# A change to a kernel

A Trainium2 kernel in raw Bass. Each change is traced through the code before it is run; then its result is given, and at the end why.

## The inputs

From the reference program:

~~~python
D_MODEL = 1024
BATCH = 1
SEQ = 1024
DEPTH = 2
EPS = 1e-6
D_ATT = D_MODEL // 2
D_HY = D_MODEL - D_ATT
ATT_HEADS = 4
ATT_V_DIM = D_ATT // ATT_HEADS
ATT_QK_DIM = ATT_V_DIM // 2
ROPE_DIM = ATT_QK_DIM // 4
ROPE_THETA = 500000.0
Q_BLOCK = 128
HY_SHORT_CONV = 3
HY_EMB_BANDS = 16
HY_EMB_DIM = 1 + 2 * HY_EMB_BANDS
HY_FILTER_FF = 64
HY_TARGET = 1e-2
HY_FAST_DECAY = 0.3
HY_SLOW_DECAY = 1.5
HY_MIN_DECAY = math.log(HY_TARGET) / HY_SLOW_DECAY
HY_MAX_DECAY = math.log(HY_TARGET) / HY_FAST_DECAY
IN_EVEN = 3 * D_ATT + 3 * D_HY
ML_HEADS = 4
ML_V_DIM = D_MODEL // ML_HEADS
ML_QK_DIM = ML_V_DIM // 2
ML_CHUNK = 128
SHORT_CONV = 3
ML_QK_W = 2 * ML_HEADS * ML_QK_DIM
IN_ODD = ML_QK_W + 2 * D_MODEL + 4 * ML_HEADS
N_GROUPS = 4
EXPERTS_PER_GROUP = 8
N_EXPERTS = N_GROUPS * EXPERTS_PER_GROUP
TOP_K = 2
D_EXPERT = D_MODEL // 2
MOE_BLOCK = 128
N_EVEN = (DEPTH + 1) // 2
N_ODD = DEPTH // 2
kernel_name = 'hybrid_diffattn_hyena_mlstm_hmoe_encoder'
~~~

The reference program's inputs, by name, type and shape:

~~~text
x: float32 [1, 1024, 1024]
mix_norm: float32 [2, 1024]
ffn_norm: float32 [2, 1024]
ev_w_in: float32 [1, 1024, 3072]
ev_q_norm: float32 [1, 64]
ev_k_norm: float32 [1, 64]
ev_lam_q1: float32 [1, 64]
ev_lam_k1: float32 [1, 64]
ev_lam_q2: float32 [1, 64]
ev_lam_k2: float32 [1, 64]
ev_subln: float32 [1, 128]
ev_hy_conv_w: float32 [1, 3, 1536]
ev_hy_conv_b: float32 [1, 1536]
ev_hy_f_w1: float32 [1, 33, 64]
ev_hy_f_b1: float32 [1, 64]
ev_hy_f_freq: float32 [1, 64]
ev_hy_f_w2: float32 [1, 64, 64]
ev_hy_f_b2: float32 [1, 64]
ev_hy_f_w3: float32 [1, 64, 1024]
ev_hy_skip: float32 [1, 512]
ev_w_out: float32 [1, 1024, 1024]
od_w_in: float32 [1, 1024, 3088]
od_conv_w: float32 [1, 3, 1024]
od_conv_b: float32 [1, 1024]
od_gate_b: float32 [1, 16]
od_out_norm: float32 [1, 1024]
od_w_out: float32 [1, 1024, 1024]
moe_wg: float32 [2, 1024, 4]
moe_bg: float32 [2, 4]
moe_we: float32 [2, 1024, 32]
moe_be: float32 [2, 32]
moe_w1: float32 [2, 32, 1024, 512]
moe_w3: float32 [2, 32, 1024, 512]
moe_w2: float32 [2, 32, 512, 1024]
~~~

## The kernel

This version passes the check below. Parts that the changes do not touch are left out, as marked.

~~~python
from contextlib import ExitStack
import numpy as np
import concourse.bass as bass
from concourse import mybir
F32 = mybir.dt.float32
F32R = mybir.dt.float32r
I32 = mybir.dt.int32
ALU = mybir.AluOpType
ACT = mybir.ActivationFunctionType
AX = mybir.AxisListType.X
P = 128
D = 1024
T = 1024
NT = T // P
# ... lines 15 to 26 left out
MH = 4
MV = 256
MVA = MV + 1
GROWS = 36
NEG = -1e30
KSCALE = 128 ** -0.5
NG = 4
# ... lines 34 to 52 left out
def build(nc, I, out):
    ctx = ExitStack()
    with ctx:
# ... lines 56 to 68 left out
        def take(n):
            assert n <= POOL, n
            return pool[:n]
# ... lines 72 to 79 left out
        def sb(stack, name, shape, dt=F32, side=None):
            return stack.enter_context(nc.sbuf_tensor(name, shape, dt, side=side))
# ... lines 82 to 96 left out
        psum = ctx.enter_context(nc.psum_tensor("psum", [P, 8, 512], F32))
# ... lines 98 to 128 left out
        def refill(sp, first, last, done, each):
            for n in range(first, last):
                if n + RING < S_END:
                    sp.wait_ge(done, each * (n - first + 1))
# ... lines 133 to 146 left out
        def first_norm(src, gain):
            (gain_in, squared, mean_ok, root_ok, recip_ok, xn_ok, tr_lo, tr_hi, copied_lo, copied_hi) = take(10)
            x_in = pool[10:10 + NT // 2]
            with ExitStack() as st:
# ... lines 151 to 158 left out
                with nc.Block() as block:
# ... lines 160 to 188 left out
                    def _(dve):
# ... lines 190 to 197 left out
                        nc.vector.reciprocal(rs[:], sd[:]).then_inc(recip_ok, 1)
                        dve.wait_ge(recip_ok, 1)
# ... lines 200 to 224 left out
        def attention_project(q, kH, kL, v):
            (proj, qk_read, squared, summed, mean_ok, root_ok, normed, turned, qk_moved, v_copied, tab_in,
             chain, x_high, x_rest, w_high, w_rest, k_rest) = take(17)
            with ExitStack() as st:
# ... lines 229 to 241 left out
                with nc.Block() as block:
# ... lines 243 to 279 left out
                    def _(act):
                        def split_w(c):
                            chunk_wait(act, S_ATT + c)
                            for half in range(2):
                                ks = slice(4 * half, 4 * half + 4)
                                nc.scalar.copy(wH[:, c % 2, ks, :], wide(S_ATT + c)[:, ks, :]).then_inc(w_high, 1)
                        def split_x(i):
                            if i < 3 * NT:
                                if i >= 2:
                                    act.wait_ge(proj, i - 1)
                                nc.scalar.copy(xH[:, i % 2, :, :], tile(i % NT)).then_inc(x_high, 1)
# ... lines 291 to 300 left out
                        for i in range(STEPS):
# ... lines 302 to 307 left out
                            nc.scalar.activation(stat[:, 1, i % 2, :], stat[:, 0, i % 2, :], ACT.Sqrt,
                                                 scale=(64.0 if i < NT else 1.0)).then_inc(root_ok, 1)
# ... lines 310 to 314 left out
                        for j in range(NT):
                            act.wait_ge(proj, STEPS + j + 1)
                            nc.scalar.copy(v[:, j, :], psum[:, (STEPS + j) % 4, :]).then_inc(v_copied, 1)
# ... lines 318 to 394 left out
        def attention(q, kH, kL, v, o):
            (scored, max_neg, expd, comb, turned_lo, turned_hi, wt_lo, wt_hi, summed, o_copied, lam_in, lam_ok,
             chain, q_high, q_rest) = take(15)
            with ExitStack() as st:
# ... lines 399 to 401 left out
                wT = sb(st, "attn_wT", [P, 2, NT, P])
# ... lines 403 to 414 left out
                with nc.Block() as block:
# ... lines 416 to 470 left out
                    def _(pool_e):
                        for i in range(STEPS):
                            h, j = divmod(i, NT)
                            b, piece = i % 2, q[:, h, j * P:(j + 1) * P]
                            if i >= 2:
                                pool_e.wait_ge(scored, 2 * i - 2)
                            nc.gpsimd.tensor_copy(qH[:, b, :], piece).then_inc(q_high, 1)
                            pool_e.wait_ge(q_high, i + 1)
# ... lines 479 to 522 left out
                    def _(act):
# ... lines 524 to 536 left out
                        def keep(i):
                            h, j = divmod(i, NT)
                            act.wait_ge(summed, i + 1)
                            nc.scalar.activation(o[:, j, h * DV:(h + 1) * DV], psum[:, OB, (i % 2) * DV:(i % 2 + 1) * DV],
                                                 ACT.Copy, scale=r[:, i, 0:1]).then_inc(o_copied, 1)
# ... lines 542 to 558 left out
        def head_norm(name, o, heads, width, gain, post, gate, yT):
# ... lines 560 to 564 left out
            with ExitStack() as st:
# ... lines 566 to 570 left out
                with nc.Block() as block:
# ... lines 572 to 582 left out
                    def _(act):
                        def squares(j):
                            if j >= 2:
                                act.wait_ge(squared, j - 1)
                            for h in range(heads):
                                cols = slice(h * width, (h + 1) * width)
# ... lines 589 to 608 left out
                    def _(dve):
# ... lines 610 to 619 left out
                        for j in range(NT):
# ... lines 621 to 625 left out
                            for h in range(heads):
                                cols = slice(h * width, (h + 1) * width)
# ... lines 628 to 630 left out
                            ins.then_inc(scaled, 1)
                    if gate is not None:
                        @block.gpsimd
                        def _(pool_e):
                            for j in range(NT):
                                pool_e.wait_ge(scaled, j + 1)
                                pool_e.wait_ge(gate_in[j % 2], 16 * (j // 2 + 1))
# ... lines 638 to 640 left out
                    def _(pe):
                        for j in range(NT):
                            pe.wait_ge(scaled if gate is None else gated, j + 1)
# ... lines 644 to 653 left out
        def out_phase(name, yT, yL, s0, xsrc, xdst, gain):
# ... lines 655 to 657 left out
            with ExitStack() as st:
# ... lines 659 to 667 left out
                dst = xdst.rearrange("(j p) d -> p j d", p=P)
                STEPS = 2 * NT
                with nc.Block() as block:
                    @block.sync
                    def _(sp):
# ... lines 673 to 675 left out
                        for j in range(NT):
                            sp.wait_ge(added, NT + j + 1)
                            sp.dma_start(dst[:, j, :], x_all[:, j, :]).then_inc(stored, 16)
# ... lines 679 to 692 left out
                    def _(act):
                        def split_w(c):
                            chunk_wait(act, s0 + c)
                            for half in range(2):
                                ks = slice(4 * half, 4 * half + 4)
                                nc.scalar.copy(wH[:, c, ks, :], wide(s0 + c)[:, ks, :]).then_inc(w_high, 1)
                        for j in range(NT):
                            js = slice(j * P, (j + 1) * P)
                            nc.scalar.copy(yH[:, :, js], yT[:, :, js]).then_inc(y_high, 1)
# ... lines 702 to 751 left out
                    def _(dve):
# ... lines 753 to 772 left out
                        for i in range(STEPS):
# ... lines 774 to 784 left out
                            nc.vector.reciprocal(rs[:, one], sd[:, one]).then_inc(recip_ok, 1)
                            dve.wait_ge(recip_ok, j + 1)
# ... lines 787 to 797 left out
        def hyena_project(z, yT, xnH, o, gain, post, hidden, consts):
# ... lines 799 to 801 left out
            with ExitStack() as st:
# ... lines 803 to 832 left out
                with nc.Block() as block:
# ... lines 834 to 844 left out
                    def _(pe):
                        def turn(j):
                            pe.wait_ge(scaled, j + 1)
# ... lines 848 to 882 left out
                    def _(act):
# ... lines 884 to 901 left out
                        def split_w(i):
                            if i < STEPS:
# ... lines 904 to 907 left out
                                nc.scalar.copy(wH[:, i % 2, :, :], block_of(wide, i)).then_inc(w_high, 1)
                        split_w(0)
                        for n in range(4):
                            nc.scalar.copy(xnH[x_piece(n)], xnT[x_piece(n)]).then_inc(x_high, 1)
# ... lines 912 to 935 left out
                    def _(dve):
# ... lines 937 to 961 left out
                        def scale(j):
                            dve.wait_ge(root_ok, j + 1)
                            dve.wait_ge(chain, did(nc.vector.reciprocal(rs[:, j, :], sd[:, j, :])))
# ... lines 965 to 968 left out
                            ins.then_inc(scaled, 1)
# ... lines 970 to 987 left out
                        for i in range(STEPS):
# ... lines 989 to 1001 left out
                            dst = (z[:, ct, :], a, yT[:, 4 + ct, :])[c]
# ... lines 1003 to 1018 left out
        def hyena_filter(z, zT, hidden, consts, hs, hd, hinv):
# ... lines 1020 to 1023 left out
            with ExitStack() as st:
                dec = sb(st, "hy_decay", [P, 2, 512])
                both_abs = sb(st, "hy_abs", [P, 2, 2, 512])
                size = sb(st, "hy_size", [P, 2, 512])
# ... lines 1028 to 1030 left out
                with nc.Block() as block:
# ... lines 1032 to 1064 left out
                    def _(act):
# ... lines 1066 to 1071 left out
                        for n in range(NT):
# ... lines 1073 to 1079 left out
                            if n == 0:
                                act.wait_ge(sized, 1)
                                nc.scalar.activation(total[0:1, :], hs[0:1, 0, :], ACT.Abs).then_inc(patched, 1)
                            if n % 2 == 0:
                                act.wait_ge(turned, n + 1)
                                nc.scalar.copy(zT[:, n, :], psum[:, 4, :]).then_inc(moved[0], 1)
                    @block.gpsimd
                    def _(pool_e):
                        pool_e.wait_ge(patched, 1)
                        for n in range(1, NT):
                            pool_e.wait_ge(sized, n + 1)
                            if n > 1:
                                pool_e.wait_ge(gathered_up, n - 1)
                            nc.gpsimd.tensor_tensor(total[:], total[:], size[:, n % 2, :], ALU.add).then_inc(gathered_up, 1)
                    @block.vector
                    def _(dve):
# ... lines 1096 to 1118 left out
                        nc.vector.reciprocal(hinv[:], psum[:, SUM + 1, 0:HC]).then_inc(row_ok, 1)
# ... lines 1120 to 1124 left out
        def hyena_forward(z, zT, hs, hd, Z):
# ... lines 1126 to 1128 left out
            with ExitStack() as st:
# ... lines 1130 to 1140 left out
                with nc.Block() as block:
# ... lines 1142 to 1171 left out
                    def _(act):
                        def keep(r, dst, rows=slice(None)):
                            act.wait_ge(done, r + 1)
                            nc.scalar.copy(dst, psum[rows, r % 8, :]).then_inc(copied, 1)
# ... lines 1176 to 1188 left out
                    def _(dve):
# ... lines 1190 to 1196 left out
                        for kt in range(NF):
# ... lines 1198 to 1202 left out
                            for s in range(4):
                                dst = acc if s == 0 else tmp
# ... lines 1205 to 1267 left out
        def router(layer, slots, slot_gate, ctrl):
            (tab_in, logit_ok, shifted, expd, picked, placed, marked, listed, chain, moved) = take(10)
            with ExitStack() as st:
# ... lines 1271 to 1286 left out
                gi = t("gi", [P, NT, NG])
# ... lines 1288 to 1318 left out
                with nc.Block() as block:
                    @block.sync
                    def _(sp):
                        for dst, src in ((wr, I["r_w"][layer]), (br, I["r_b"][layer].partition_broadcast(P)),
                                         (cst, I["c_router"].partition_broadcast(P)), (tok, I["c_tok"])):
                            sp.dma_start(dst[:], src).then_inc(tab_in, 16)
# ... lines 1325 to 1359 left out
                    def _(dve):
# ... lines 1361 to 1366 left out
                        def cols(a, n):
# ... lines 1368 to 1462 left out
        def experts(layer, slots, slot_gate, total):
# ... lines 1464 to 1468 left out
            with ExitStack() as st:
                nm = str(layer)
# ... lines 1471 to 1490 left out
                def first(e):
# ... lines 1492 to 1508 left out
                with nc.Block() as block:
# ... lines 1510 to 1539 left out
                    def _(pool_e):
                        def fetch(b, e):
                            if not (first(e) or second(e)):
                                pool_e.wait_ge(x_hi, e - 1)
                            nc.gpsimd.tensor_copy(idx[:, b:b + 1], slots[:, bass.ds(e, 1)]).then_inc(idx_ok, 1)
                            pool_e.wait_ge(idx_ok, e + 1)
                            pool_e.sem_inc(met, 1)
# ... lines 1547 to 1551 left out
                        def give(b, e):
                            if not first(e):
                                pool_e.wait_ge(given, gave + 16 * e)
                            nc.gpsimd.tensor_copy(yidx[:, b:b + 1], slots[:, bass.ds(e, 1)]).then_inc(yidx_ok, 1)
                            pool_e.wait_ge(yidx_ok, e + 1)
                            pool_e.wait_ge(y_moved, e + 1)
                            pool_e.sem_inc(met, 1)
# ... lines 1559 to 1563 left out
                        pool_e.wait_ge(blank, 1)
# ... lines 1565 to 1575 left out
                    def _(pe):
                        def product(banks, xh, xl, b, e, c, half, ks):
# ... lines 1578 to 1580 left out
                            for o, bank in enumerate(banks):
                                cols = slice(512 * o, 512 * o + 512)
# ... lines 1583 to 1588 left out
                            for o, bank in enumerate(banks):
                                cols = slice(512 * o, 512 * o + 512)
# ... lines 1591 to 1648 left out
                    def _(act):
                        def split(b, e, c, half):
# ... lines 1651 to 1655 left out
                            nc.scalar.copy(half_of(wH, b, e, c, half), raw(e, c, half)).then_inc(w_high, 1)
                        def move_x(e):
                            for half, turned in ((0, x_lo), (1, x_hi)):
                                act.wait_ge(turned, e + 1)
                                nc.scalar.copy(xgH[:, 4 * half:4 * half + 4, :], quarter(half)).then_inc(xh_ok, 1)
                        def store_y(b, e, at_e, c):
# ... lines 1662 to 1664 left out
                            nc.scalar.activation(y[:, b, :], psum[:, 5:7, :].rearrange("p a b -> p (a b)"), ACT.Copy,
                                                 scale=slot_gate[:, bass.ds(e, 1)]).then_inc(y_moved, 1)
# ... lines 1667 to 1671 left out
                        def move_hid(e):
                            act.wait_ge(h_turned, e + 1)
                            nc.scalar.copy(hidH[:], quarter(4)).then_inc(hh_ok, 1)
# ... lines 1675 to 1744 left out
        def overflow(layer, slots, slot_gate, ctrl, total):
# ... lines 1746 to 1750 left out
            with ExitStack() as st:
                nm = str(layer)
                idx = sb(st, "oidx" + nm, [P, 1], I32)
                xg = sb(st, "oxg" + nm, [P, D])
                xgT = sb(st, "oxgT" + nm, [P, KD, P])
                act_h = sb(st, "oact_h" + nm, [P, DE])
                hid = sb(st, "ohid" + nm, [P, DE])
                hidT = sb(st, "ohidT" + nm, [P, 4, P])
                y = sb(st, "oy" + nm, [P, D])
                w = sb(st, "ow" + nm, [P, 3, 4096])
# ... lines 1761 to 1769 left out
                with nc.Block() as block:
# ... lines 1771 to 1778 left out
                    def _(pool_e):
                        nc.gpsimd.memset(xg[:], 0.0).then_inc(blank, 1)
                        pool_e.wait_ge(blank, 1)
                        def one(i):
                            nc.gpsimd.tensor_copy(idx[:], slots[:, bass.ds(i + NE, 1)]).then_inc(idx_ok, 1)
                            pool_e.wait_ge(idx_ok, i + 1)
                            pool_e.sem_inc(met, 1)
                            pool_e.indirect_dma_start(
# ... lines 1787 to 1790 left out
                            pool_e.wait_ge(ye_lo, i + 1)
                            pool_e.wait_ge(ye_hi, i + 1)
                            pool_e.sem_inc(met, 1)
                            pool_e.indirect_dma_start(
# ... lines 1795 to 1797 left out
                        run(pool_e, one)
                    @block.tensor
                    def _(pe):
                        def one(i):
# ... lines 1802 to 1814 left out
                            ins.then_inc(h_ok, 1)
# ... lines 1816 to 1831 left out
                    def _(act):
                        def one(i):
                            act.wait_ge(x_turned, i + 1)
                            nc.scalar.copy(xgT[:, 0:4, :], quarter(0)).then_inc(xt_lo, 1)
                            act.wait_ge(h_ok, i + 1)
                            nc.scalar.activation(act_h[:], psum[:, 2, :], ACT.Silu).then_inc(silu_ok, 1)
                            act.wait_ge(y_ok, i + 1)
                            nc.scalar.activation(y[:, 0:512], psum[:, 5, :], ACT.Copy,
                                                 scale=slot_gate[:, bass.ds(i + NE, 1)]).then_inc(ye_lo, 1)
# ... lines 1841 to 1856 left out
        def renorm(src, gain):
            (gain_in, squared, mean_ok, root_ok, recip_ok, xn_ok, tr_lo, tr_hi, copied_lo, copied_hi) = take(10)
            x_in = pool[10:10 + NT]
            with ExitStack() as st:
# ... lines 1861 to 1866 left out
                with nc.Block() as block:
# ... lines 1868 to 1874 left out
                    def _(act):
# ... lines 1876 to 1881 left out
                        def move(j):
                            act.wait_ge(tr_lo, j + 1)
                            nc.scalar.copy(xnT[:, 0:4, j * P:(j + 1) * P],
# ... lines 1885 to 1896 left out
                    def _(dve):
# ... lines 1898 to 1909 left out
                        for j in range(NT):
                            one = slice(j, j + 1)
                            dve.wait_ge(root_ok, j + 1)
                            nc.vector.reciprocal(rs[:, one], sd[:, one]).then_inc(recip_ok, 1)
                            if j + 1 < NT:
                                mean(j + 1)
                            dve.wait_ge(recip_ok, j + 1)
# ... lines 1917 to 1937 left out
        def moe(layer, total):
            with ExitStack() as m:
                nm = str(layer)
                slots = sb(m, "slots" + nm, [P, NBLKP], I32)
                slot_gate = sb(m, "slot_gate" + nm, [P, NBLKP])
                ctrl = sb(m, "ctrl" + nm, [P, 17], I32)
# ... lines 1944 to 1947 left out
        def ml_project_qk(qkT, G, xnH):
            (proj, padded, convolved, silued, weights_in, edges, evac, chain, x_high, x_rest, w_high, w_rest,
             gate_high, gate_rest) = take(14)
            with ExitStack() as st:
# ... lines 1952 to 1966 left out
                with nc.Block() as block:
# ... lines 1968 to 1998 left out
                    def _(act):
                        def split_w(i):
                            if i < CONV:
# ... lines 2002 to 2005 left out
                                nc.scalar.copy(wH[:, i % 2, :, :], block_of(wide, i)).then_inc(w_high, 1)
                        def silu(i):
                            act.wait_ge(convolved, i + 1)
                            nc.scalar.activation(qkT[:, i, :], acc[:, i % 2, :], ACT.Silu).then_inc(silued, 1)
                        split_w(0)
                        for n in range(4):
                            nc.scalar.copy(xnH[x_piece(n)], xnT[x_piece(n)]).then_inc(x_high, 1)
                        split_w(1)
                        act.wait_ge(weights_in, 48)
                        nc.scalar.copy(gwH[:], gw[:]).then_inc(gate_high, 1)
                        for i in range(CONV):
# ... lines 2017 to 2019 left out
                            nc.scalar.copy(up[:, i % 2, 1:T + 1],
# ... lines 2021 to 2026 left out
                        for j in range(NT):
                            act.wait_ge(proj, CONV + j + 1)
                            nc.scalar.copy(G[:, j, :], psum[:, j, 0:4 * GROWS]).then_inc(evac, 1)
# ... lines 2030 to 2064 left out
        def ml_project_vo(vA, xnH):
            (proj, evac, staged0, staged1, edges, w_high, w_rest) = take(7)
            staged = (staged0, staged1)
            with ExitStack() as st:
                so = sb(st, "ml_sigmoid_o", [P, 2, MV])
                wH = sb(st, "w_high_vo", [P, 2, KD, MV], F32R)
                C0 = S_ML + 2
                HEADS = 2 * MH
                STEPS, O0 = HEADS * NT, MH * NT
                def columns(w, n):
                    return w(C0 + n // 2)[:, :, (n % 2) * MV:(n % 2 + 1) * MV]
                with nc.Block() as block:
# ... lines 2077 to 2080 left out
                    def _(pe):
                        for s in range(STEPS):
# ... lines 2083 to 2088 left out
                            for k in range(KD):
                                last = split_product(psum[:, s % 8, 0:MV], (xnH[:, k, js], xnL[:, k, js]),
# ... lines 2091 to 2094 left out
                    def _(act):
                        def split_w(n):
                            if n < HEADS:
# ... lines 2098 to 2101 left out
                                nc.scalar.copy(wH[:, n % 2, :, :], columns(wide, n)).then_inc(w_high, 1)
# ... lines 2103 to 2105 left out
                        for s in range(STEPS):
                            n, j = divmod(s, NT)
                            act.wait_ge(proj, s + 1)
                            bank = psum[:, s % 8, 0:MV]
                            if s < O0:
                                nc.scalar.copy(vA[:, j, n, 0:MV], bank).then_inc(evac, 1)
                            else:
# ... lines 2113 to 2117 left out
                                act.dma_start(so_d[j * P:(j + 1) * P, (n - MH) * MV:(n - MH + 1) * MV], so[:, b, :]
# ... lines 2119 to 2124 left out
                    def _(dve):
                        nc.vector.memset(vA[:, :, :, MV:MVA], 1.0).then_inc(edges, 1)
# ... lines 2127 to 2131 left out
        def ml_gates(G, cols, colb, apr, qkT, kn):
            (bias_in, rows_ok, shifted, sized, expd, logd, ready, powered, turned, moved, flipped, diag_ok,
             chain, k_turned, k_moved) = take(15)
            with ExitStack() as st:
# ... lines 2136 to 2144 left out
                with nc.Block() as block:
# ... lines 2146 to 2149 left out
                    def _(pe):
                        for gate in range(2):
                            for c in range(NT):
                                dst = psum[0:GROWS, 2 * gate + c // 4, (c % 4) * P:(c % 4 + 1) * P]
                                o = 2 * GROWS * gate
                                nc.tensor.matmul(dst, G[:, c, o:o + GROWS], ident[:], start=True, stop=False)
                                last = nc.tensor.matmul(dst, G[:, NT - 1 - c, o + GROWS:o + 2 * GROWS], flip[:],
                                                        start=False, stop=True)
                        last.then_inc(rows_ok, 1)
                        for j in range(NT):
                            if j >= 2:
                                pe.wait_ge(k_moved, j - 1)
                            for h in range(MH):
                                last = nc.tensor.transpose(psum[:, 4 + j % 2, h * P:(h + 1) * P],
                                                           qkT[:, 4 + h, j * P:(j + 1) * P], ident[:])
# ... lines 2165 to 2175 left out
                        nc.tensor.matmul(psum[:, 7, 0:160], flip[:], cols[:, :, :, 32:36],
# ... lines 2177 to 2182 left out
                    def _(act):
# ... lines 2184 to 2186 left out
                        nc.scalar.activation(KW, KW, ACT.Exp, scale=-1.0).then_inc(expd, 1)
                        act.wait_ge(expd, 1)
                        nc.scalar.activation(KW, KW, ACT.Ln, bias=1.0).then_inc(logd, 1)
                        for j in range(NT):
                            act.wait_ge(k_turned, j + 1)
                            nc.scalar.copy(kn[:, j, :], psum[:, 4 + j % 2, :]).then_inc(k_moved, 1)
# ... lines 2193 to 2195 left out
                        nc.scalar.activation(ENM, ENM, ACT.Exp, scale=-1.0).then_inc(powered, 1)
                        nc.scalar.activation(KW, KW, ACT.Exp).then_inc(powered, 1)
                    @block.vector
                    def _(dve):
# ... lines 2200 to 2224 left out
                        did(V.tensor_tensor(chunked(WI), mst[:, 0:NT].unsqueeze(2).broadcast_to([GROWS, NT, P]),
# ... lines 2226 to 2229 left out
                        V.tensor_tensor(ap[:].unsqueeze(2), mst[:, 0:NT].unsqueeze(2), last, ALU.subtract
# ... lines 2231 to 2233 left out
                        V.tensor_tensor(dg[:], ap[:].unsqueeze(2).broadcast_to([GROWS, NT, GROWS]),
                                        ident[0:GROWS, 0:GROWS].unsqueeze(1).broadcast_to([GROWS, NT, GROWS]),
                                        ALU.mult).then_inc(diag_ok, 1)
                        dve.wait_ge(turned, 1)
                        flat = cols[:].rearrange("p q c g -> p (q c g)")
                        for b in range(3):
                            n = min(14, 5 * NT - 14 * b) * GROWS
                            V.tensor_copy(flat[:, b * 14 * GROWS:b * 14 * GROWS + n], psum[:, 4 + b, 0:n]
                                          ).then_inc(moved, 1)
                        dve.wait_ge(flipped, 1)
                        dve.wait_ge(moved, 3)
                        step(V.tensor_copy(colb[:], psum[:, 7, 0:160].rearrange("p (q c h) -> p q c h", q=5, c=NT)))
                        did(V.tensor_scalar(cols[:, 1, :, :], cols[:, 1, :, :], KSCALE, None, ALU.mult))
                        did(V.tensor_scalar(colb[:, 1, :, :], colb[:, 1, :, :], KSCALE, None, ALU.mult))
                        dve.wait_ge(flipped, 2)
# ... lines 2249 to 2266 stand in the diff
                STATED = UNITS - 2 * MH
                def unit(u):
                    c, gi = divmod(u, 2 * MH)
                    d, h = divmod(gi, MH)
                    n = NT - 1 - c if d else c
                    col = (lambda q: colb[:, q, c, h:h + 1]) if d else (lambda q: cols[:, q, c, h:h + 1])
                    return c, d, h, gi, n, col
                with nc.Block() as block:
                    @block.tensor
                    def _(pe):
                        def scores(u):
                            c, d, h, gi, n, col = unit(u)
# ... lines 2279 to 2286 stand in the diff
                                pe.wait_ge(c_ok, u - 2 * MH + 1)
                                if u - 2 * MH >= 1:
                                    pe.wait_ge(t_ok, u - 2 * MH)
                                nc.tensor.matmul(psum[:, QB, 0:MVA], qkT[:, h, t], C[:, gi, :],
                                                 start=True, stop=True).then_inc(qc_ok, 1)
                        def values(u):
                            c, d, h, gi, n, col = unit(u)
                            b = u % 2
                            pe.wait_ge(scw_ok, u + 1)
                            if u >= 2:
                                pe.wait_ge(num_ok, u - 1)
                            nc.tensor.matmul(psum[:, 4 + b, 0:MVA], scw[:, b, :], vA[:, n, h, :],
                                             start=True, stop=True).then_inc(v_ok, 1)
                            if u < STATED:
                                pe.wait_ge(kw_ok, u + 1)
                                if u >= 2:
                                    pe.wait_ge(c_ok, u - 1)
                                nc.tensor.matmul(psum[:, 6 + b, 0:MVA], kw[:, b, :], vA[:, n, h, :],
                                                 start=True, stop=True).then_inc(cc_ok, 1)
                        scores(0)
                        scores(1)
                        for u in range(UNITS):
                            if u + 2 < UNITS:
                                scores(u + 2)
                            values(u)
                    @block.scalar
                    def _(act):
                        def inter(u):
                            c, d, h, gi, n, col = unit(u)
                            if c:
                                act.wait_ge(qc_ok, u - 2 * MH + 1)
                                if u - 2 * MH >= 3:
                                    act.wait_ge(num_ok, u - 2)
                                nc.scalar.activation(t1[:, u % 3, :], psum[:, QB, 0:MVA], ACT.Copy,
# ... lines 2321 to 2345 stand in the diff
                        did = Tally(chain)
                        def exponent(u):
                            c, d, h, gi, n, col = unit(u)
                            dve.wait_ge(s_ok, u + 1)
                            if u >= 2:
                                dve.wait_ge(w_ok, u - 1)
                            V.scalar_tensor_tensor(out=e0[:, u % 2, :], in0=psum[:, SB[u % 3], P:2 * P], scalar=col(0),
# ... lines 2353 to 2376 stand in the diff
                                    V.scalar_tensor_tensor(out=C[:, gi, :], in0=C[:, gi, :],
                                                           scalar=apr[:, c, 32 * d + h:32 * d + h + 1],
                                                           in1=psum[:, 6 + b, 0:MVA], op0=ALU.mult, op1=ALU.add
# ... lines 2380 to 2400 stand in the diff
                                exponent(u + 1)
                            weigh(u)
                            if u:
                                finish(u - 1)
                        finish(UNITS - 1)
                end_phase()
        first_norm(I["x"], I["mix_norm"][0, :])
        with ExitStack() as mixer:
            with ExitStack() as att:
                q = sb(att, "q_turned", [P, AH, T], side="right")
                kH = sb(att, "k_high", [P, AH, T], F32R, side="right")
                kL = sb(att, "k_rest", [P, AH, T], F32R, side="right")
                v = sb(att, "v_att", [P, NT, 512], side="right")
                attention_project(q, kH, kL, v)
                yT, yL = sb_pair(mixer, "yT", [P, KD, T])
                o = yT[:, 4:8, :].rearrange("p k t -> p (k t)").rearrange("p (j c) -> p j c", j=NT)
                attention(q, kH, kL, v, o)
            with ExitStack() as hy:
                z = sb(hy, "z", [P, HC, T])
                hinv = sb(hy, "hinv", [P, HC])
                with ExitStack() as filt:
# ... lines 2422 to 2429 left out
                    hs, hd = both[:, 0:NT, :], both[:, NT:2 * NT, :]
                    hyena_filter(z, zT, hidden, consts, hs, hd, hinv)
                Z = sb(hy, "Z", [P, 4, NF, 512])
                hyena_forward(z, zT, hs, hd, Z)
                hyena_inverse(z, zT, Z, hinv, yT)
            out_phase("0", yT, yL, S_OUT0, I["x"], xs, I["ffn_norm"][0, :])
        moe(0, xs)
        renorm(xs, I["mix_norm"][1, :])
        hs = xnT[:].rearrange("p k t -> p (k t)").rearrange("p (j c) -> p j c", j=NT)
        with ExitStack() as ml:
            qkT = sb(ml, "ml_qkT", [P, 8, T])
            G = sb(ml, "ml_G", [P, NT, 4 * GROWS])
            with ExitStack() as proj:
                xnH = sb(proj, "xn_high1", [P, KD, T], F32R, side="right")
                ml_project_qk(qkT, G, xnH)
                vA = sb(ml, "ml_v", [P, NT, MH, MVA])
                ml_project_vo(vA, xnH)
            kn = sb(ml, "ml_k", [P, NT, 512])
            cols = sb(ml, "ml_cols", [P, 5, NT, GROWS])
# ... lines 2449 to 2455 stand in the diff
            out_phase("1", yT, yL, S_OUT1, xs, out, I["ffn_norm"][1, :])
        moe(1, out)
        if phases[0] >= LAST_PHASE[0]:
            with nc.Block() as block:
                @block.sync
                def _(sp):
                    for n in range(RING):
                        sp.wait_ge(chunk_in[n], 16 * issued[n])
def constants():
    f = np.float32
    i = np.arange(P)
    c = {
        "c_ident": np.eye(P, dtype=f),
        "c_flip": np.ascontiguousarray(np.eye(P, dtype=f)[::-1]),
        "c_ones": np.ones((P, P), f),
        "c_upper": (i[:, None] < i[None, :]).astype(f),
# ... lines 2472 to 2495 left out
    cs = [tabs[0][0], tabs[1][0], tabs[0][1].copy(), tabs[1][1].copy()]
# ... lines 2497 to 2560 left out
~~~

## The check

Each version is built for the chip and then run in the instruction-level simulator with its race detector on. The run must end, and the outputs must be finite and agree with the reference within bounds. A version can fail by a data race, a semaphore race, a deadlock, NaN or inf, wrong values, a read of memory that it has not written, or a refusal by the build. The simulator fills memory that was never written with NaN and refuses most reads of bytes that still belong to an earlier tile.

## Change 1, to the kernel above

~~~diff
--- before.py
+++ after.py
@@ -2249,18 +2249,17 @@
                         did(V.tensor_copy(apr[:], psum[:, 4, 0:NT * GROWS].rearrange("p (c g) -> p c g", c=NT)))
                 end_phase()
         @phase
-        def ml_scan(qkT, kn, vA, cols, colb, apr, hs):
+        def ml_scan(qkT, kn, vA, cols, colb, apr, hs, G):
             (s_ok, qc_ok, v_ok, cc_ok, e_ok, w_ok, scw_ok, t_ok, num_ok, h_ok, c_ok, kw_ok, den_ok,
-             chain, recip_ok) = take(15)
+             chain, recip_ok, kept, scaled_ok, added_ok) = take(18)
             with ExitStack() as st:
                 C = sb(st, "ml_state", [P, 2 * MH, MVA])
-                e0 = sb(st, "ml_exponent", [P, 2, P])
-                wT = sb(st, "ml_weight", [P, 2, P])
-                scw = sb(st, "ml_scores", [P, 2, P])
-                kw = sb(st, "ml_kw", [P, 2, P])
+                small = G[:].rearrange("p j c -> p (j c)")[:, 0:8 * P].rearrange("p (n b s) -> p n b s", n=4, b=2)
+                e0, wT, scw, kw = (small[:, n] for n in range(4))
                 t1 = sb(st, "ml_inter", [P, 3, MVA])
-                num = sb(st, "ml_num", [P, 2, MVA])
-                den = sb(st, "ml_den", [P, 2, 2])
+                num = sb(st, "ml_num", [P, 4, MVA])
+                den = sb(st, "ml_den", [P, 2, 2, 2])
+                kq = sb(st, "ml_kq", [P, NT, MH, P])
                 UNITS = NT * 2 * MH
                 SB, QB = (0, 1, 3), 2
                 FIRST = UNITS // 2
@@ -2279,8 +2278,11 @@
                             b = SB[u % 3]
                             t = slice(n * P, (n + 1) * P)
                             if u >= 3:
-                                pe.wait_ge(scw_ok, u - 2)
-                            nc.tensor.matmul(psum[:, b, 0:P], qkT[:, 4 + h, t], qkT[:, h, t], start=True, stop=True)
+                                pe.wait_ge(e_ok, u - 2)
+                                if u - 3 < FIRST:
+                                    pe.wait_ge(kept, u - 2)
+                            if u < FIRST:
+                                nc.tensor.matmul(psum[:, b, 0:P], qkT[:, 4 + h, t], qkT[:, h, t], start=True, stop=True)
                             nc.tensor.matmul(psum[:, b, P:2 * P], col(4).broadcast_to([P, P]), ident[:],
                                              start=True, stop=True).then_inc(s_ok, 1)
                             if c:
@@ -2321,25 +2323,45 @@
                                                      scale=col(1)).then_inc(t_ok, 1)
                         def scaled(u):
                             c, d, h, gi, n, col = unit(u)
-                            act.wait_ge(recip_ok, u + 1)
-                            nc.scalar.activation(hs[:, n, h * MV:(h + 1) * MV], num[:, u % 2, 0:MV], ACT.Copy,
-                                                 scale=den[:, u % 2, 1:2]).then_inc(h_ok, 1)
+                            act.wait_ge(recip_ok, u // 2 + 1)
+                            nm = num[:, u % 4, 0:MV]
+                            nc.scalar.activation(hs[:, n, h * MV:(h + 1) * MV] if u < FIRST else nm, nm, ACT.Copy,
+                                                 scale=den[:, (u // 2) % 2, 1, u % 2:u % 2 + 1]
+                                                 ).then_inc(h_ok if u < FIRST else scaled_ok, 1)
                         for u in range(UNITS):
+                            if u + 1 < UNITS:
+                                inter(u + 1)
                             act.wait_ge(e_ok, u + 1)
+                            if u < FIRST:
+                                c, d, h, gi, n, col = unit(u)
+                                nc.scalar.copy(kq[:, n, h, :], psum[:, SB[u % 3], 0:P]).then_inc(kept, 1)
                             if u >= 2:
                                 act.wait_ge(scw_ok, u - 1)
                             nc.scalar.activation(wT[:, u % 2, :], e0[:, u % 2, :], ACT.Exp).then_inc(w_ok, 1)
-                            inter(u)
-                            if 2 <= u < FIRST + 2:
-                                scaled(u - 2)
+                            if u >= 4:
+                                scaled(u - 4)
+                        for u in range(UNITS - 4, UNITS):
+                            scaled(u)
                     @block.gpsimd
                     def _(pool_e):
-                        for u in range(STATED):
+                        def add(u):
                             c, d, h, gi, n, col = unit(u)
-                            if u >= 2:
-                                pool_e.wait_ge(cc_ok, u - 1)
-                            nc.gpsimd.tensor_scalar(kw[:, u % 2, :], kn[:, n, h * P:(h + 1) * P], col(3), None,
-                                                    ALU.mult).then_inc(kw_ok, 1)
+                            dst = hs[:, n, h * MV:(h + 1) * MV]
+                            if u == FIRST:
+                                pool_e.wait_ge(h_ok, FIRST)
+                            pool_e.wait_ge(scaled_ok, u - FIRST + 1)
+                            nc.gpsimd.tensor_tensor(dst, dst, num[:, u % 4, 0:MV], ALU.add).then_inc(added_ok, 1)
+                        for u in range(UNITS):
+                            if u < STATED:
+                                c, d, h, gi, n, col = unit(u)
+                                if u >= 2:
+                                    pool_e.wait_ge(cc_ok, u - 1)
+                                nc.gpsimd.tensor_scalar(kw[:, u % 2, :], kn[:, n, h * P:(h + 1) * P], col(3), None,
+                                                        ALU.mult).then_inc(kw_ok, 1)
+                            if u - 4 >= FIRST:
+                                add(u - 4)
+                        for u in range(UNITS - 4, UNITS):
+                            add(u)
                     @block.vector
                     def _(dve):
                         V = nc.vector
@@ -2353,24 +2375,29 @@
                                                    in1=(cap_b if d else cap_f)[:], op0=ALU.add, op1=ALU.min
                                                    ).then_inc(e_ok, 1)
                         def weigh(u):
+                            c, d, h, gi, n, col = unit(u)
                             dve.wait_ge(w_ok, u + 1)
                             if u >= 2:
                                 dve.wait_ge(v_ok, u - 1)
-                            V.scalar_tensor_tensor(out=scw[:, u % 2, :], in0=psum[:, SB[u % 3], 0:P], scalar=KSCALE,
-                                                   in1=wT[:, u % 2, :], op0=ALU.mult, op1=ALU.mult
+                            dve.wait_ge(kept, min(u + 1, FIRST))
+                            V.scalar_tensor_tensor(out=scw[:, u % 2, :], in0=kq[:, n, h, :],
+                                                   scalar=KSCALE, in1=wT[:, u % 2, :], op0=ALU.mult, op1=ALU.mult
                                                    ).then_inc(scw_ok, 1)
                         def finish(u):
                             c, d, h, gi, n, col = unit(u)
                             b = u % 2
                             dve.wait_ge(v_ok, u + 1)
-                            if 2 <= u < FIRST + 2:
-                                dve.wait_ge(h_ok, u - 1)
+                            if u >= 4:
+                                if u - 4 < FIRST:
+                                    dve.wait_ge(h_ok, u - 3)
+                                else:
+                                    dve.wait_ge(added_ok, u - 3 - FIRST)
                             if c:
                                 dve.wait_ge(t_ok, u - 2 * MH + 1)
-                                V.tensor_tensor(num[:, b, :], t1[:, u % 3, :], psum[:, 4 + b, 0:MVA], ALU.add
+                                V.tensor_tensor(num[:, u % 4, :], t1[:, u % 3, :], psum[:, 4 + b, 0:MVA], ALU.add
                                                 ).then_inc(num_ok, 1)
                             else:
-                                V.tensor_copy(num[:, b, :], psum[:, 4 + b, 0:MVA]).then_inc(num_ok, 1)
+                                V.tensor_copy(num[:, u % 4, :], psum[:, 4 + b, 0:MVA]).then_inc(num_ok, 1)
                             if u < STATED:
                                 dve.wait_ge(cc_ok, u + 1)
                                 if c:
@@ -2380,21 +2407,22 @@
                                                            ).then_inc(c_ok, 1)
                                 else:
                                     V.tensor_copy(C[:, gi, :], psum[:, 6 + b, 0:MVA]).then_inc(c_ok, 1)
-                            dve.wait_ge(num_ok, u + 1)
-                            q = num[:, b, MV:MVA]
-                            V.scalar_tensor_tensor(out=den[:, b, 0:1], in0=q, scalar=-1.0, in1=q, op0=ALU.mult,
-                                                   op1=ALU.max).then_inc(den_ok, 1)
-                            dve.wait_ge(den_ok, u + 1)
-                            dve.wait_ge(chain, did(V.tensor_scalar(den[:, b, 0:1], den[:, b, 0:1], col(2), None,
-                                                                   ALU.max)))
-                            V.reciprocal(den[:, b, 1:2], den[:, b, 0:1]).then_inc(recip_ok, 1)
-                            if c >= NT // 2:
-                                dst = hs[:, n, h * MV:(h + 1) * MV]
-                                dve.wait_ge(recip_ok, u + 1)
-                                first = (NT - 1 - c) * 2 * MH + (1 - d) * MH + h
-                                dve.wait_ge(h_ok, first + 1)
-                                V.scalar_tensor_tensor(out=dst, in0=num[:, b, 0:MV], scalar=den[:, b, 1:2],
-                                                       in1=dst, op0=ALU.mult, op1=ALU.add).then_inc(h_ok, 1)
+                            if b:
+                                g = (u // 2) % 2
+                                q = num[:, 2 * g:2 * g + 2, MV:MVA]
+                                size = den[:, g, 0, :].unsqueeze(2)
+                                floor = (colb if d else cols)[:, 2, c, h - 1:h + 1].unsqueeze(2)
+                                dve.wait_ge(num_ok, u + 1)
+                                V.scalar_tensor_tensor(out=size, in0=q, scalar=-1.0, in1=q, op0=ALU.mult,
+                                                       op1=ALU.max).then_inc(den_ok, 1)
+                                dve.wait_ge(den_ok, u // 2 + 1)
+                                dve.wait_ge(chain, did(V.tensor_tensor(size, size, floor, ALU.max)))
+                                if u >= 5:
+                                    if u - 4 < FIRST:
+                                        dve.wait_ge(h_ok, u - 3)
+                                    else:
+                                        dve.wait_ge(scaled_ok, u - 3 - FIRST)
+                                V.reciprocal(den[:, g, 1, :], den[:, g, 0, :]).then_inc(recip_ok, 1)
                         exponent(0)
                         for u in range(UNITS):
                             if u + 1 < UNITS:
@@ -2449,7 +2477,7 @@
             colb = sb(ml, "ml_colb", [P, 5, NT, MH])
             apr = sb(ml, "ml_decay", [P, NT, GROWS])
             ml_gates(G, cols, colb, apr, qkT, kn)
-            ml_scan(qkT, kn, vA, cols, colb, apr, hs)
+            ml_scan(qkT, kn, vA, cols, colb, apr, hs, G)
         with ExitStack() as ml:
             yT, yL = sb_pair(ml, "yT1", [P, KD, T])
             head_norm("ml", hs, MH, MV, I["od_out_norm"], 1.0, so_d, yT)
~~~

### Trace

1. Hunks in order.
- H1: argument `G`; `take(18)` adds `kept, scaled_ok, added_ok`; `e0, wT, scw, kw` become views of `G`; `num` gets 4 slots; `den` is [P,2,2,2]; new `kq`.
- H2: `scores` waits on `e_ok` and `kept` instead of `scw_ok`; the K·Q matmul into `psum[:, b, 0:P]` runs only for u < FIRST.
- H3: ACT runs `inter(u + 1)` first, copies the bank to `kq` (`kept`), and `scaled` lags by 4; POOL gains `add` (`added_ok`).
- H4: `weigh` reads `kq`; `finish` writes `num[:, u % 4]` under new waits.
- H5: `den` is computed per pair on odd u; the DVE update of `hs` goes.
- H6: the call passes `G`.

2. Constants. UNITS = 64, FIRST = 32, STATED = 56, SB = (0,1,3), QB = 2. `G` has 8·144 = 1152 columns; the view takes 1024, four groups [2,128]. Its last readers are the `ml_gates` matmuls, and that phase closes with `end_phase()`, whose body is left out. Each view is written before it is read. The size of POOL is left out; `attention_project` takes 17, this takes 18.

3. Space. Added: `kq` 16384 bytes, `num` +2056, `den` +16; removed 4·1024. Net +14360 bytes per partition. The resident buffers are left out, so no total can be formed.

4. `kq` coverage. For u < 32, c = 0..3: d = 0 gives n = 0..3, d = 1 gives n = 7..4. For u ≥ 32: d = 0 reads n = 4..7, d = 1 reads n = 3..0. K·Q depends on n and h only, so the values match. `dve.wait_ge(kept, min(u + 1, FIRST))` covers the writer in both halves.

5. Do ACT and DVE meet in one score bank? The copy at u follows `act.wait_ge(e_ok, u + 1)`, so `exponent(u)` has finished reading SB[u%3]; that also implies `s_ok` ≥ u+1, raised by the later matmul, and the Trainium skill, "TensorE: Matmul & The Clock Gate", states that matmuls complete in program order. The next DVE read is `exponent(u+3)`, after `scores(u+3)`, which waits `kept` ≥ u+1 (`u - 2` at u+3). At u = 34, u−3 = 31, wait 32; from 35 only `e_ok`. `weigh` no longer reads PSUM, so dropping `scw_ok` there loses nothing.

6. Deadlock through `inter(u + 1)`? At ACT iteration u, with v = u+1 ≥ 8: needs `qc_ok` ≥ u−6, that is `scores(u+1)`, and for v ≥ 11 `num_ok` ≥ u−1, that is `finish(u-2)`. PE issues `scores(u+1)` before `values(u-1)`; it needs `e_ok`, `kept` ≥ u−1 (iteration u−2), `c_ok` ≥ u−6 (`finish(u-7)`), `t_ok` ≥ u−7 (`inter(u)`, iteration u−1). DVE runs `finish(u-2)` after `weigh(u-1)`, which needs Exp of iteration u−1. `finish(u-2)` needs `t_ok` from `inter(u-2)` and `h_ok` ≥ u−5, `scaled(u-6)` in iteration u−2. All are earlier. PE before that point: `values(u-2)` needs `weigh(u-2)`, also earlier.

7. `scaled(u-4)` in iteration u waits `recip_ok` ≥ (u−4)//2+1, from `finish` of at most u−3, in DVE iteration u−2. That `finish(w)`, w odd, needs `scaled(w-4)` from iteration w. For u = 4: `scaled(0)` needs `finish(1)`, which needs only v_ok 2, cc_ok 2. `finish(4)` needs h_ok 1 (iteration 4). `finish(5)` needs h_ok 2 (iteration 5), whose `inter(6)` has c = 0. The tail `scaled(60..63)` needs recip 31, 31, 32, 32; 32 pairs give 32.

8. POOL order: iteration u does kw(u), then `add(u-4)` for u ≥ 36. kw(37) sits behind `add(32)`, needing h_ok 32 (ACT iteration 35) and scaled_ok 1 (iteration 36). ACT iteration 36 needs `scores(37)`, issued after `values(34)` (kw 34), and `finish(34)`. `values(37)` needs kw(37). ACT iteration u never needs beyond `values(u-2)`, so no cycle. `finish(36)` waits added_ok ≥ 1 = `add(32)`; ACT iteration 36 does not need `finish(36)`. `finish(63)` waits 28; 32 adds occur.

9. `num` slot reuse. `finish(u)` overwrites slot u%4: readers are `scaled(u-4)` (h_ok ≥ u−3, or `add(u-4)` through added_ok ≥ u−35, which follows scaled_ok) and the DVE read of column MV, complete before the recip that `scaled` waited for. At u = 35 the wait is h_ok 32, at u = 36 added_ok 1. In-place `scaled` touches 0:MV after recip, hence after num_ok. Pair g = (u//2)%2 maps to slots 2g, 2g+1: u = 3 gives 2,3; u = 5 gives 0,1, equal to u%4.

10. `den`. `den[:, g, 1, :]` is rewritten at odd u after h_ok ≥ u−3 or scaled_ok ≥ u−35, i.e. `scaled(u-4)` and, by count, `scaled(u-5)`. u = 35: h_ok 32 covers 30 and 31; u = 37: scaled_ok 2 covers 32 and 33. `den[:, g, 0, :]` is rewritten after the top-of-`finish` wait, which implies the recip of pair u−4 finished. `floor` at odd h takes h−1:h+1 with the same c and d, matching `col(2)` of both units. The chain num_ok → den_ok → chain → reciprocal closes each same-engine read-after-write.

11. `hs`. `add(32)` waits h_ok ≥ 32, so all first-half ACT writes land first; each (n,h) is added once. POOL operands `dst` and `num` are SBUF, legal. The old `first` wait is subsumed.

12. Removed ordering for `t1` and QB. `inter(v)` still waits `num_ok` ≥ v−2 before rewriting t1[v%3]; for v = 8..10 the slots are fresh. QB is rewritten after `t_ok` ≥ u−8, `inter(u-1)`. `C` is rewritten in `finish(u)` after t_ok ≥ u−7, following the qc matmul.

13. `e0`, `wT`, `scw`, `kw` double buffers. `exponent(u)` waits w_ok ≥ u−1; Exp waits scw_ok ≥ u−1; `weigh` waits v_ok ≥ u−1; kw waits cc_ok ≥ u−1. Each covers the previous reader of the slot.

14. Semaphores. h_ok now has ACT alone as incrementer, scaled_ok ACT, added_ok POOL, kept ACT; each count is unambiguous. New DVE operands all start at partition 0; `weigh` has two SBUF inputs in one quadrant. The Trainium skill, "SBUF — State Buffer", says such an op blocks against POOL reads, a stall only.

15. Weighing. No race, cycle or index error appears in the printed lines. Residual risk is build refusal from 14 KiB more SBUF or `take(18)`, neither decidable here. The riskiest new access is the ACT copy from the score bank, closed by `act.wait_ge(e_ok, u + 1)` and `pe.wait_ge(kept, u - 2)`. The forecast is a pass.

Verdict before the run: it passes the check (chance of passing: 70 in 100).

### Result

The version passed the check. It also gave the right result on a Trainium2 chip.

## Why change 1 passed

A near version failed with a data race:

~~~text
PsumBankConflict: PSUM bank conflict (core 0): Activation READ(psum) and the earlier DVE READ(psum) both use PSUM bank 0, partitions 0-31, and nothing orders them: the earlier instruction is DVE instruction #1249 and engine Activation is only synchronized with DVE instructions through #1248.
[cut]
~~~

From that version to this one:

~~~diff
--- before.py
+++ after.py
@@ -2279,5 +2279,5 @@
                             t = slice(n * P, (n + 1) * P)
                             if u >= 3:
-                                pe.wait_ge(scw_ok, u - 2)
+                                pe.wait_ge(e_ok, u - 2)
                                 if u - 3 < FIRST:
                                     pe.wait_ge(kept, u - 2)
@@ -2330,11 +2330,10 @@
                                                  ).then_inc(h_ok if u < FIRST else scaled_ok, 1)
                         for u in range(UNITS):
-                            if u < FIRST:
-                                c, d, h, gi, n, col = unit(u)
-                                act.wait_ge(s_ok, u + 1)
-                                nc.scalar.copy(kq[:, n, h, :], psum[:, SB[u % 3], 0:P]).then_inc(kept, 1)
                             if u + 1 < UNITS:
                                 inter(u + 1)
                             act.wait_ge(e_ok, u + 1)
+                            if u < FIRST:
+                                c, d, h, gi, n, col = unit(u)
+                                nc.scalar.copy(kq[:, n, h, :], psum[:, SB[u % 3], 0:P]).then_inc(kept, 1)
                             if u >= 2:
                                 act.wait_ge(scw_ok, u - 1)
@@ -2381,8 +2380,6 @@
                             if u >= 2:
                                 dve.wait_ge(v_ok, u - 1)
-                            if u >= FIRST:
-                                dve.wait_ge(kept, FIRST)
-                            V.scalar_tensor_tensor(out=scw[:, u % 2, :],
-                                                   in0=psum[:, SB[u % 3], 0:P] if u < FIRST else kq[:, n, h, :],
+                            dve.wait_ge(kept, min(u + 1, FIRST))
+                            V.scalar_tensor_tensor(out=scw[:, u % 2, :], in0=kq[:, n, h, :],
                                                    scalar=KSCALE, in1=wT[:, u % 2, :], op0=ALU.mult, op1=ALU.mult
                                                    ).then_inc(scw_ok, 1)
~~~

The most fragile access is the new ScalarE copy `nc.scalar.copy(kq[:, n, h, :], psum[:, SB[u % 3], 0:P])`. It reads columns 0:P of the bank whose columns P:2P VectorE reads in `exponent(u)`. The Trainium skill, "PSUM — Partial Sum Buffer", states that two engines on one bank × quadrant collide, reads against reads and disjoint columns included. Colliding readers mostly get wrong data.

`act.wait_ge(e_ok, u + 1)` stands above the copy, so `exponent(u)` has finished with the bank. `weigh` now reads `kq` from SBUF after `dve.wait_ge(kept, min(u + 1, FIRST))`. The bank's next users are `scores(u + 3)`, held by `e_ok` and `kept` ≥ u+1, and `exponent(u + 3)`, which follows it through `s_ok`.

In the near version the copy waited only on `act.wait_ge(s_ok, u + 1)`. `exponent` waits on the same condition, so nothing ordered the two reads. At u = 0, SB[0] is bank 0, which matches "Activation READ(psum) and the earlier DVE READ(psum) both use PSUM bank 0". Instruction #1249 is likely `exponent(0)`. In that version `weigh` also read the bank for u < FIRST without a wait on `kept`. That read waited on `dve.wait_ge(w_ok, u + 1)`, raised by the Exp that follows the copy in ScalarE's queue, so it is not the earlier DVE read that the message names.

The trace in hindsight. Step 5 decided it: it asked whether ACT and DVE meet in a score bank and closed the question with `act.wait_ge(e_ok, u + 1)` and `pe.wait_ge(kept, u - 2)`. The near version's message names that conflict. Step 2 rested on left-out lines: the body of `end_phase()`, which orders the reuse of `G`, and the size of POOL. Step 3 could form no SBUF total. The pass settles all three: `take(18)` fits, the net +14360 bytes per partition fit, and the views of `G` are ordered after the `ml_gates` matmuls.

To carry over. When a change adds a ScalarE read of a PSUM bank that VectorE also reads, check that the two reads are ordered against each other, as here by the new read's wait on the VectorE instruction's own semaphore, and not only each behind the matmul. Disjoint columns of one bank still collide.
